# A change to a kernel

A Trainium2 kernel in raw Bass. Each change is traced through the code before it is run; then its result is given, and at the end why.

## The inputs

From the reference program:

~~~python
D_MODEL = 1024
BATCH = 1
SEQ = 256
DEPTH = 2
CHUNK = 64
N_META = 16
CONV_WIDTH = 31
POOL_WINDOWS = (2, 4, 8, 16)
N_POOL_GROUPS = len(POOL_WINDOWS)
POOL_GROUP = D_MODEL // N_POOL_GROUPS
D_FF = 2816
N_EXPERTS = 8
TOP_K = 2
D_FF_EXPERT = 3584
N_MIX_A = (DEPTH + 1) // 2
N_MIX_B = DEPTH // 2
N_DENSE = (DEPTH + 1) // 2
N_MOE = DEPTH // 2
RMS_EPS = 1e-6
LN_EPS = 1e-5
DEPTH_2 = 1
HEAD_DIM = 64
NSA_HEADS = 8
NSA_KV_GROUPS = 2
NSA_HPG = NSA_HEADS // NSA_KV_GROUPS
NSA_WIDTH = NSA_HEADS * HEAD_DIM
NSA_KV_WIDTH = NSA_KV_GROUPS * HEAD_DIM
CMP_LEN = 32
CMP_STRIDE = 16
CMP_HIDDEN = 2 * HEAD_DIM
SLC_BLOCK = 64
SLC_TOPN = 16
WINDOW = 512
MOBA_HEADS = 8
MOBA_WIDTH = MOBA_HEADS * HEAD_DIM
MOBA_BLOCK = 256
MOBA_TOPK = 3
TOTAL_HEADS = NSA_HEADS + MOBA_HEADS
Q_CHUNK = 32
COL_WIDTHS = (NSA_WIDTH, 6 * NSA_KV_WIDTH, 3 * NSA_HEADS, NSA_WIDTH, 3 * MOBA_WIDTH, MOBA_WIDTH, 2 * D_MODEL)
DEPTH_3 = 1
LRU_W = 256
LRU_BLOCKS = 4
LRU_BLOCK_W = LRU_W // LRU_BLOCKS
def setup_inputs(seed=0):
    out = dict(first_inputs(seed))
    for name, value in second_inputs(seed + 1).items():
        if name != "x":
            out[name + "_2"] = value
    for name, value in third_inputs(seed + 2).items():
        if name != "x":
            out[name + "_3"] = value
    return out
def setup_inputs(seed=0):
    import zlib
    import numpy as np
    out = dict(_drawn_inputs(seed))
    spreads = {}
    factors = {'cmp_pe_k_2': 8.0,
     'norm_mix_g_3': 5.151,
     'lru_ba_3': 26.22,
     'lru_bx_3': 8.0,
     'mlstm_ig_b_3': 64.0,
     'norm_ffn_g_3': 5.549,
     'final_norm_g_3': 7.673}
    for name, (base, spread) in spreads.items():
        noise = np.random.default_rng([zlib.crc32(name.encode()), seed]).standard_normal(out[name].shape)
        drawn = base * np.exp(spread * noise) if base else spread * noise
        out[name] = __import__('jax').numpy.asarray(drawn.astype(out[name].dtype))
    for name, factor in factors.items():
        out[name] = (out[name] * factor).astype(out[name].dtype)
    return out
~~~

## The kernel

This version passes the check below. Parts that the changes do not touch are left out, as marked.

~~~python
from contextlib import ExitStack
import numpy as np
import concourse.bass as bass
from concourse import mybir
F32 = mybir.dt.float32
U32 = mybir.dt.uint32
I32 = mybir.dt.int32
ALU = mybir.AluOpType
ACT = mybir.ActivationFunctionType
AX = mybir.AxisListType
P = 128
D = 1024
KD = D // P
META = 16
SEQ = 256
T0 = META + SEQ
CONVW = 31
FF = 2816
KF = FF // P
E_FF = 3584
KE = E_FF // P
NE = 8
CAP = 80
MAX_ITEMS = NE + 2 * SEQ // CAP
WIDE = 256
CH = 12
RING = 7
PE_TAPS = 16
NEG = -1.0e30
EPS = 1e-6
LN_EPS = 1e-5
CMP_N = 15
VECS = [
# ... lines 34 to 40 left out
VOFF = {}
NV = 0
# ... lines 43 to 45 left out
STAGES = [
# ... lines 47 to 51 left out
BOFF = {}
NBLK = 0
# ... lines 54 to 57 left out
MOE_BLK = KE * KD + 4 * KE
MOE_CH = MOE_BLK // CH
assert MOE_BLK % CH == 0 and MOE_CH % RING == 0
C_MOE = BOFF["moe"] // CH
C_POST = C_MOE + NE * MOE_CH
AHEAD = RING - 1
N_POST = -(-(-(-NBLK // CH) - C_POST - AHEAD) // RING) * RING + AHEAD
NCH = C_POST + N_POST
def nsa_slope(g, p):
    return float(np.float32(2.0 ** (-8.0 * (2 * (4 * g + p) + 1) / 16)))
def moba_slope(h):
    return float(np.float32(2.0 ** (-8.0 * (2 * h + 2) / 16)))
def program(nc, w_stream, vec_in, h_in, out):
    with ExitStack() as ctx:
        def sb(name, shape, dt=F32):
            return ctx.enter_context(nc.sbuf_tensor(name, shape, dt))
        def sem(name):
            return ctx.enter_context(nc.semaphore(name))
        ps = ctx.enter_context(nc.psum_tensor("ps", [P, 8, 512], F32))
# ... lines 77 to 88 left out
        ident = sb("ident", [P, P])
# ... lines 90 to 100 left out
        iota_cap = sb("iota_cap", [P, CAP])
        iota16 = sb("iota16", [P, 16])
        def vcol(name, j=0, n=1, rows=P):
            return vec[0:rows, VOFF[name] + j:VOFF[name] + j + n]
# ... lines 105 to 111 left out
        x_tok = big[:, 2560:2560 + 2 * D].rearrange("p (t d) -> p t d", t=2)
        x_item = big[:, 4608:4608 + KD * CAP].rearrange("p (k c) -> p k c", k=KD)
        y_item = big[:, 5248:5248 + KD * CAP].rearrange("p (k c) -> p k c", k=KD)
        hid_item = big[:, 0:KE * CAP].rearrange("p (k c) -> p k c", k=KE)
        y_tok = big[:, 5888:5888 + D]
        pick = big[:, 6912:6912 + 2 * CAP].rearrange("p (t c) -> p t c", t=2)
        pick2 = big[:, 7072:7072 + 2 * CAP].rearrange("p (t c) -> p t c", t=2)
        wpick = big[:, 7232:7232 + 2 * CAP].rearrange("p (t c) -> p t c", t=2)
        wpick2 = big[:, 7392:7392 + 2 * CAP].rearrange("p (t c) -> p t c", t=2)
        w_row = big[:, 7552:7552 + SEQ]
# ... lines 122 to 133 left out
        gap = small[:, 48:64].rearrange("p (t e) -> p t e", t=2)
# ... lines 135 to 142 left out
        at12 = small[:, 248:252]
# ... lines 144 to 171 left out
        S = {}
# ... lines 173 to 202 left out
        QA, KC, VC, KS, KW, ZA, QB, KB, ZB, MG = 0, 4, 5, 6, 7, 8, 12, 16, 20, 24
# ... lines 204 to 206 left out
        def taken(taker, stage, p):
            return S[f"{stage}_{taker[p]}"], taker[:p + 1].count(taker[p])
        @block.sync
        def _(sp):
            def slot(c):
                return ring[:, c % RING, :]
# ... lines 213 to 247 left out
        def _(pe):
# ... lines 249 to 251 left out
            def claim(b):
                if b in bank_owner:
                    pe.wait_ge(*bank_owner.pop(b))
            def block_of(b):
                c = b // CH
                first = c != at_chunk[0]
                if first:
# ... lines 259 to 262 left out
                    elif c < C_POST + AHEAD:
                        pe.wait_ge(moe_landed[c % RING], items[0] * (16 * (MOE_CH // RING)) + 16)
                    else:
                        pe.wait_ge(post_landed[c % RING], 16 * ((c - C_POST - AHEAD) // RING + 1))
                return ring[:, c % RING, (b % CH) * WIDE:(b % CH + 1) * WIDE], first
            def begun(first, mm):
                if first:
                    mm.then_inc(pre_begun if at_chunk[0] < C_MOE else post_begun, 1)
            def pair(b0, kt, src, t, bank, done, inputs=None):
                claim(bank)
                claim(bank + 1)
                for k in range(kt):
# ... lines 275 to 277 left out
                    for half in range(2):
# ... lines 279 to 282 left out
                        if k == kt - 1:
                            mm.then_inc(done, 1)
            def token_pair(b0, src, bank, done):
                claim(bank)
                claim(bank + 1)
                for k in range(KD):
                    w, first = block_of(b0 + k)
                    for t in range(2):
                        mm = pe.matmul(ps[:, bank + t, 0:WIDE], src[:, k, t * P:(t + 1) * P], w,
                                       start=(k == 0), stop=(k == KD - 1))
                        if t == 0:
                            begun(first, mm)
                        if k == KD - 1:
                            mm.then_inc(done, 1)
            def sum_squares(i, t):
                for k in range(KD):
                    pe.wait_ge(S["sq_ready"], 8 * i + k + 1)
                    mm = pe.matmul(ps[:, 7, 0:t], ones[:, 0:P], sq[:, k, 0:t], start=(k == 0), stop=(k == KD - 1))
                mm.then_inc(S["sum_done"], 1)
            def after_norm(i):
                return lambda k: pe.wait_ge(S["normed"], 8 * i + k + 1)
            pe.wait_ge(S["consts_ready"], 1)
            pe.wait_ge(S["vec_landed"], 16)
            sum_squares(0, T0)
            def conv_tile(j):
                pe.wait_ge(S["glu_done"], j + 1)
                pe.wait_ge(S["diag_ready"], PE_TAPS * (j + 1))
                claim(6)
                for tap in range(PE_TAPS):
                    mm = pe.matmul(ps[:, 6, 0:T0], diag[:, j % 2, tap, :], conv_u[:, j, tap:tap + T0],
                                   start=(tap == 0), stop=(tap == PE_TAPS - 1))
                mm.then_inc(S["conv_done"], 1)
                bank_owner[6] = (S["conv_ready"], j + 1)
            for j in range(8):
                b = 2 * (j % 3)
                pair(BOFF["pw1"] + j * KD, KD, lambda k: hn[:, k, :], T0, b, S["pw1_done"],
                     after_norm(0) if j == 0 else None)
                bank_owner[b] = (S["glu_done"], j + 1)
# ... lines 321 to 329 left out
            for j in range(4):
                b = 2 * (j % 3)
                pair(BOFF["pw2"] + j * KD, KD, lambda k: sq[:, k, :], T0, b, S["pw2_done"],
                     (lambda k: pe.wait_ge(S["ln_silu"], k + 1)) if j == 0 else None)
                bank_owner[b] = (S["h1_ready"], 2 * j + 1)
                bank_owner[b + 1] = (S["h1_ready"], 2 * j + 2)
            def ffn(n, norm_i, t, hidden, b_in, b_out):
                sum_squares(norm_i, t)
                for p in range(KF):
                    b = 2 * (p % 3)
                    pair(b_in + p * KD, KD, lambda k: hn[:, k, 0:t], t, b, S["ffn_gu"],
                         after_norm(norm_i) if p == 0 else None)
                    bank_owner[b] = (S["ffn_sig"], n * KF + p + 1)
                    bank_owner[b + 1] = (S["ffn_hid"], n * KF + p + 1)
                for j in range(4):
                    b = 2 * (j % 3)
                    pair(b_out + j * KF, KF, lambda k: hidden[:, k, 0:t], t, b, S["ffn_down"],
                         (lambda k: pe.wait_ge(S["ffn_hid"], n * KF + k + 1)) if j == 0 else None)
                    bank_owner[b] = (S["ffn_out"], 8 * n + 2 * j + 1)
                    bank_owner[b + 1] = (S["ffn_out"], 8 * n + 2 * j + 2)
            ffn(0, 2, T0, hid0, BOFF["ffn0_in"], BOFF["ffn0_out"])
            sum_squares(3, T0)
            for g in range(4):
                b = 2 * (g % 3)
                pe.wait_ge(S["pooled"], g + 1)
                pair(BOFF["pool"] + 2 * g, 2, lambda k: sq256[:, 2 * g + k, :], SEQ, b, S["pool_done"])
                bank_owner[b] = (S["x_ready"], 2 * g + 1)
                bank_owner[b + 1] = (S["x_ready"], 2 * g + 2)
# ... lines 358 to 364 left out
            pe.wait_ge(S["chosen"], 1)
            pe.matmul(ps[:, 6, 16:24], upto[:, :], hot[:, 0, :], start=True, stop=True)
            pe.matmul(ps[:, 6, 24:32], ones[:, 0:P], hot[:, 0, :], start=True, stop=False)
            pe.matmul(ps[:, 6, 24:32], upto[:, :], hot[:, 1, :], start=False, stop=True)
            pe.matmul(ps[:, 6, 32:40], ones[:, 0:P], hot[:, 0, :], start=True, stop=False)
            pe.matmul(ps[:, 6, 32:40], ones[:, 0:P], hot[:, 1, :], start=False, stop=True)\
              .then_inc(S["ranks_done"], 1)
            pe.wait_ge(S["x_ready"], 8)
            for t in range(2):
                for k in range(KD):
                    mm = pe.transpose(ps[:, 2 * t + k // 4, (k % 4) * P:(k % 4 + 1) * P],
                                      hn[:, k, t * P:(t + 1) * P], ident[:, :])
                mm.then_inc(S["xt_done"], 1)
            bank_owner.clear()
            pe.wait_ge(S["xt_ready"], 2)
            assert at_chunk[0] == C_MOE - 1
            pe.wait_ge(S["table_ready"], 1)
            items.append(pe.value_load(table[0:1, 16:17], min_val=NE, max_val=MAX_ITEMS))
            with pe.Fori(0, items[0]) as i:
                blk = [0, -1]
                def moe_block():
                    b, blk[0] = blk[0], blk[0] + 1
                    c = b // CH
                    first = c != blk[1]
                    blk[1] = c
                    s = (C_MOE + c) % RING
                    if first:
                        pe.wait_ge(moe_landed[s], i * (16 * (MOE_CH // RING)) + 16 * (c // RING + 1))
                    return ring[:, s, (b % CH) * WIDE:(b % CH + 1) * WIDE], first
                def moe_pair(kt, src, bank, done):
                    for k in range(kt):
                        w, first = moe_block()
                        for half in range(2):
                            mm = pe.matmul(ps[:, bank + half, 0:CAP], w[:, half * P:half * P + P], src[:, k, :],
                                           start=(k == 0), stop=(k == kt - 1))
                            if half == 0 and first:
                                mm.then_inc(moe_begun, 1)
                            if k == kt - 1:
                                mm.then_inc(done, 1)
                pe.wait_ge(S["picks_ready"], i + 1)
                pe.wait_ge(S["moe_out"], i * 4 + 1)
                for k in range(KD):
                    for t in range(2):
                        mm = pe.matmul(ps[:, k // 4, (k % 4) * CAP:(k % 4 + 1) * CAP],
                                       x_tok[:, t, k * P:(k + 1) * P], pick[:, t, :], start=(t == 0), stop=(t == 1))
                mm.then_inc(S["pick_done"], 1)
                for t in range(2):
                    mm = pe.transpose(ps[0:CAP, 2, t * P:(t + 1) * P], wpick[:, t, :], ident[:, :])
                mm.then_inc(S["wt_done"], 1)
                pe.wait_ge(S["pick_ready"], i + 1)
                for p in range(KE):
                    if p == 1:
                        pe.wait_ge(S["wt_ready"], i + 1)
                    if p >= 3:
                        pe.wait_ge(S["moe_sig"], i * KE + (p - 2))
                        pe.wait_ge(S["moe_hid"], i * KE + (p - 2))
                    moe_pair(KD, x_item, 2 * (p % 3), S["moe_gu"])
                pe.wait_ge(S["moe_hid"], i * KE + KE)
                for j in range(4):
                    if j == 3:
                        pe.wait_ge(S["moe_y"], i * 4 + 1)
                    moe_pair(KE, hid_item, 2 * (j % 3), S["moe_down"])
                for j in range(4):
                    pe.wait_ge(S["moe_y"], i * 4 + (j + 1))
                    for k in (2 * j, 2 * j + 1):
                        mm = pe.transpose(ps[0:CAP, 6 + k // 4, (k % 4) * P:(k % 4 + 1) * P], y_item[:, k, :],
                                          ident[:, :])
                    if j % 2:
                        mm.then_inc(S["moe_yt_done"], 1)
                for k in range(KD):
                    if k % 4 == 0:
                        pe.wait_ge(S["moe_yt"], i * 2 + (k // 4 + 1))
                    mm = pe.matmul(ps[:, k // 2, (k % 2) * SEQ:(k % 2 + 1) * SEQ], y_tok[0:CAP, k * P:(k + 1) * P],
                                   w_row[0:CAP, :], start=True, stop=True)
                    if k % 2:
                        mm.then_inc(S["moe_sum"], 1)
            at_chunk[0] = C_POST - 1
            pe.wait_ge(S["moe_all"], 1)
            sum_squares(5, SEQ)
            sum_squares(6, SEQ)
            for p in range(23):
                b = 2 * (p % 3)
                if p < 20:
                    pair(BOFF["w_in2"] + p * KD, KD, lambda k: hn256[:, k, :], SEQ, b, S["in2_done"],
                         after_norm(6) if p == 0 else None)
                else:
                    token_pair(BOFF["w_in2"] + p * KD, hn256, b, S["in2_done"])
                bank_owner[b] = bank_owner[b + 1] = taken(taker2, "in2", p)
            for t in range(2):
                for k in range(KD):
                    mm = pe.matmul(ps[:, 6, t * 24:(t + 1) * 24], hn256[:, k, t * P:(t + 1) * P],
                                   vcol("w_gates", k * 24, 24), start=(k == 0), stop=(k == KD - 1))
            mm.then_inc(S["gl_done"], 1)
            pe.wait_ge(S["in2_act"], taker2.count("act"))
            pe.wait_ge(S["in2_dve"], taker2.count("dve"))
            bank_owner.clear()
            for kv in range(2):
                src = proj[:, KC + kv, :]
                pe_off = VOFF["pev" if kv else "pek"]
                for l in range(32):
                    w, first = block_of(BOFF["cmp"] + 16 * kv + l // 2)
                    for g in range(2):
                        lo = 64 * g
                        lw = w[lo:lo + 64, (l % 2) * P:(l % 2) * P + P]
                        mm = pe.matmul(ps[:, 2 * kv + g, 0:CMP_N], lw,
                                       src[lo:lo + 64, l:l + 16 * (CMP_N - 1) + 1:16],
                                       start=(l == 0), stop=(l == 31))
                        begun(g == 0 and l % 2 == 0 and first, mm)
# ... lines 473 to 475 left out
            for kv in range(2):
                pe.wait_ge(S["cmp_h_ready"], 2 * kv + 2)
                for g in range(2):
                    hidc = cmp_h[:, 2 * kv + g, 0:CMP_N]
                    if kv == 0:
                        mm = pe.matmul(ps[64 * g:64 * g + 64, 6, 64:64 + CMP_N], vcol("w2k", 0, 64), hidc,
                                       start=True, stop=True)
                    else:
                        mm = pe.matmul(ps[0:CMP_N, 7, 64 * g:64 * g + 64], hidc, vcol("w2v", 0, 64),
                                       start=True, stop=True)
            mm.then_inc(S["cmp_kv_done"], 1)
            pe.wait_ge(S["cmp_kv_ready"], 2)
            pe.wait_ge(S["gates_ready"], 1)
            def scores(s):
# ... lines 490 to 493 left out
                for p in range(4):
                    bank = 2 * (s % 2) + p % 2
                    if kind == "nsa":
                        lo = 64 * g
# ... lines 498 to 500 left out
                    else:
# ... lines 502 to 504 left out
                        key = proj[lo:lo + 64, KB + hd // 2, 0:n]
                    mm = pe.matmul(ps[:, bank, (p // 2) * 256:(p // 2) * 256 + n], q, key, start=True, stop=True)
                mm.then_inc(S["score_done"], 1)
            def turn(s):
                j, kind, i, g, br = subs[s]
                pe.wait_ge(S["prob_ready"], s + 1)
                for kt in range(turns[s]):
                    u = turns_before[s] + kt
                    if u >= 2:
                        pe.wait_ge(S["turned"], u - 1)
                    for p in range(4):
                        if br == "cmp":
                            mm = pe.transpose(ps[0:CMP_N, 4 + u % 2, p * P:(p + 1) * P],
                                              soft[:, s % 2, p, 0:CMP_N], ident[:, :])
                        else:
                            mm = pe.transpose(ps[:, 4 + u % 2, p * P:(p + 1) * P],
# ... lines 521 to 640 left out
            for hd in range(4):
                lo = 64 * (hd % 2)
                pe.wait_ge(S["ml_p"], hd + 1)
                for bank, lws in ((6, (v3[:, 0, 64 * hd:64 * hd + 64], v3[:, 1, 64 * hd:64 * hd + 64])),
                                  (7, (ones[:, 0:64], ones[:, 0:64]))):
                    o = ps[lo:lo + 64, bank, (hd // 2) * SEQ:(hd // 2 + 1) * SEQ]
                    pe.matmul(o, lws[0], sb_w[:, hd, 0:SEQ], start=True, stop=False)
                    mm = pe.matmul(o[:, P:SEQ], lws[1], sb_w[:, hd, SEQ:3 * P], start=False, stop=True)
            mm.then_inc(S["ml_nd_done"], 1)
            pe.wait_ge(S["lru_in"], 1)
# ... lines 651 to 663 left out
            for j in range(4):
                b = 2 * (j % 3)
                pair(BOFF["w_o3"] + j * KD, KD, lambda k: hn256[:, k, :], SEQ, b, S["wo3_done"])
                bank_owner[b] = (S["x3_ready"], 2 * j + 1)
                bank_owner[b + 1] = (S["x3_ready"], 2 * j + 2)
# ... lines 669 to 673 left out
        def _(act):
            steps = [0]
            def step(ins):
                steps[0] += 1
                ins.then_inc(S["act_step"], 1)
                act.wait_ge(S["act_step"], steps[0])
            def norm(i, src, t, ready):
                for k in range(KD):
                    ready(k)
                    act.activation(sq[:, k, 0:t], src[:, k, 0:t], ACT.Square).then_inc(S["sq_ready"], 1)
                act.wait_ge(S["var_ready"], i + 1)
                act.activation(var[:, 0:t], var[:, 0:t], ACT.Sqrt).then_inc(S["std_ready"], 1)
            act.dma_start(h[:, :, :], h_in).then_inc(S["h_landed"], 16)
            act.dma_start(vec[:, :], vec_in).then_inc(S["vec_landed"], 16)
            act.wait_ge(S["h_landed"], 16)
            norm(0, h, T0, lambda k: None)
            act.wait_ge(S["vec_landed"], 16)
            for j in range(8):
# ... lines 692 to 694 left out
                act.activation(gate_sb[:, j % 2, :], ps[:, 2 * (j % 3) + 1, 0:T0], ACT.Sigmoid,
                               bias=vcol("b_pw1", 8 + j)).then_inc(S["glu_sig"], 1)
            norm(1, conv_y, T0, lambda k: act.wait_ge(S["xc_ready"], k + 1))
            for k in range(KD):
                act.wait_ge(S["normed"], 8 * 1 + k + 1)
                act.activation(sq[:, k, :], conv_y[:, k, :], ACT.Silu, bias=vcol("ln_b", k)).then_inc(S["ln_silu"], 1)
            norm(2, h, T0, lambda k: act.wait_ge(S["h1_ready"], max(k + 1, 8)))
            def ffn(n, t):
                for p in range(KF):
                    act.wait_ge(S["ffn_gu"], n * 2 * KF + 2 * p + 2)
                    if p >= 2:
                        act.wait_ge(S["ffn_hid"], n * KF + p - 1)
                    act.activation(gate_sb[:, p % 2, 0:t], ps[:, 2 * (p % 3), 0:t], ACT.Silu).then_inc(S["ffn_sig"], 1)
            ffn(0, T0)
            norm(3, h, T0, lambda k: act.wait_ge(S["ffn_out"], k + 1))
            norm(4, x, SEQ, lambda k: act.wait_ge(S["x_ready"], 8))
            act.wait_ge(S["gap_ready"], 1)
            act.activation(gap[:, :, 1:2], gap[:, :, 0:1], ACT.Exp).then_inc(S["gap_exp"], 1)
            for t in range(2):
                act.wait_ge(S["xt_done"], t + 1)
                act.activation(x_tok[:, t, :].rearrange("p (b c) -> p b c", b=2), ps[:, 2 * t:2 * t + 2, :], ACT.Copy)\
                   .then_inc(S["xt_ready"], 1)
            act.wait_ge(S["table_ready"], 1)
            items = act.value_load(table[0:1, 16:17], min_val=NE, max_val=MAX_ITEMS)
            with act.Fori(0, items) as i:
                act.wait_ge(S["wt_done"], i + 1)
                act.activation(w_row[0:CAP, :], ps[0:CAP, 2, 0:SEQ], ACT.Copy).then_inc(S["wt_ready"], 1)
                for p in range(KE):
                    act.wait_ge(S["moe_gu"], i * (2 * KE) + (2 * p + 2))
                    if p >= 2:
                        act.wait_ge(S["moe_hid"], i * KE + (p - 1))
                    act.activation(gate_sb[:, p % 2, 0:CAP], ps[:, 2 * (p % 3), 0:CAP], ACT.Silu)\
                       .then_inc(S["moe_sig"], 1)
                for j in range(4):
                    act.wait_ge(S["moe_down"], i * 8 + (2 * j + 2))
                    b = 2 * (j % 3)
                    act.activation(y_item[:, 2 * j:2 * j + 2, :], ps[:, b:b + 2, 0:CAP], ACT.Copy)\
                       .then_inc(S["moe_y"], 1)
            norm(5, x, SEQ, lambda k: act.wait_ge(S["moe_all"], 1))
            norm(6, x, SEQ, lambda k: act.wait_ge(S["normed"], 8 * 5 + k + 1))
            for p in range(20):
                if taker2[p] != "act":
                    continue
                act.wait_ge(S["in2_done"], 2 * p + 2)
                b = 2 * (p % 3)
                act.activation(proj[:, 2 * p:2 * p + 2, :], ps[:, b:b + 2, 0:SEQ],
                               ACT.Silu if 2 * p < MG else ACT.Sigmoid).then_inc(S["in2_act"], 1)
            act.wait_ge(S["gl_done"], 1)
            act.activation(gates, ps[:, 6, 0:48], ACT.Sigmoid).then_inc(S["gates_ready"], 1)
            act.wait_ge(S["cmp_pe_ready"], 1)
            for kv in range(2):
                act.wait_ge(S["cmp_pe_ready"], kv + 1)
                for g in range(2):
                    act.activation(cmp_h[:, 2 * kv + g, 0:CMP_N], ps[:, 2 * kv + g, 0:CMP_N], ACT.Silu,
                                   bias=cmp_pe[:, kv:kv + 1]).then_inc(S["cmp_h_ready"], 1)
            def exps(s):
                j, kind, i, g, br = subs[s]
                act.wait_ge(S["s_ready"], s + 1)
                n = CMP_N if br == "cmp" else (i + 1) * P
                for p in range(4):
                    ins = act.activation(soft[:, s % 2, p, 0:n], soft[:, s % 2, p, 0:n], ACT.Exp,
                                         bias=stats[:, s % 2, 1, p:p + 1], accum_out=stats[:, s % 2, 2, p:p + 1])
                ins.then_inc(S["exp_ready"], 1)
            def copies(s):
                j, kind, i, g, br = subs[s]
                for kt in range(turns[s]):
                    u = turns_before[s] + kt
                    act.wait_ge(S["turn_done"], u + 1)
                    if j >= 1:
                        act.wait_ge(S["pv_done"], j)
                    rows_n = CMP_N if br == "cmp" else P
                    act.activation(probT[0:rows_n, prob_slot[br] + kt, :], ps[0:rows_n, 4 + u % 2, :], ACT.Copy)\
                       .then_inc(S["turned"], 1)
            exps(0)
            for s in range(len(subs)):
                if s + 1 < len(subs):
                    exps(s + 1)
                copies(s)
            norm(7, zo, SEQ, lambda k: act.wait_ge(S["wo2_ready"], k + 1))
            norm(8, x, SEQ, lambda k: act.wait_ge(S["normed"], 8 * 7 + k + 1))
            for p in range(19):
                if taker3[p] != "act":
# ... lines 777 to 818 left out
            act.activation(lru_t[:, 0, :, :], ps[:, 7, :].rearrange("p (k t) -> p k t", k=2), ACT.Abs)\
               .then_inc(S["fl_ready"], 1)
            norm(9, x, SEQ, lambda k: act.wait_ge(S["x3_ready"], k + 1))
            ffn(1, SEQ)
            norm(10, x, SEQ, lambda k: act.wait_ge(S["ffn_out"], 8 + k + 1))
        @block.vector
        def _(dve):
            steps = [0]
            def step(ins):
                steps[0] += 1
                ins.then_inc(S["dve_step"], 1)
                dve.wait_ge(S["dve_step"], steps[0])
            def inverse_root(i, t, eps):
                dve.wait_ge(S["sum_done"], i + 1)
                dve.tensor_scalar(var[:, 0:t], ps[:, 7, 0:t], 1.0 / D, eps, ALU.mult, ALU.add)\
                   .then_inc(S["var_ready"], 1)
                dve.wait_ge(S["std_ready"], i + 1)
                step(dve.reciprocal(rstd[:, 0:t], var[:, 0:t]))
            def norm(i, src, dst, gain, t, eps=EPS):
                inverse_root(i, t, eps)
                for k in range(KD):
                    dve.scalar_tensor_tensor(out=dst[:, k, 0:t], in0=src[:, k, 0:t], scalar=vcol(gain, k),
                                             in1=rstd[:, 0:t], op0=ALU.mult, op1=ALU.mult).then_inc(S["normed"], 1)
# ... lines 842 to 877 left out
            def ffn(n, norm_i, res, gain, t, hidden):
                norm(norm_i, res, hn, gain, t)
                for p in range(KF):
                    dve.wait_ge(S["ffn_sig"], n * KF + p + 1)
                    dve.tensor_tensor(hidden[:, p, 0:t], ps[:, 2 * (p % 3) + 1, 0:t], gate_sb[:, p % 2, 0:t],
                                      ALU.mult).then_inc(S["ffn_hid"], 1)
                for m in range(KD):
                    dve.wait_ge(S["ffn_down"], 8 * n + m + 1)
                    b = 2 * (m // 2 % 3) + m % 2
                    dve.tensor_tensor(res[:, m, 0:t], ps[:, b, 0:t], res[:, m, 0:t], ALU.add)\
                       .then_inc(S["ffn_out"], 1)
# ... lines 889 to 891 left out
            for g in range(4):
                src, width, at = hn[:, 2 * g:2 * g + 2, :], 1, 0
                if g:
                    dve.wait_ge(S["pooled"], g)
                for dst in (pool_a, pool_b, pool_a, pool_b)[:g + 1]:
                    at += width
                    step(dve.tensor_tensor(dst[:, :, at:T0], src[:, :, at:T0], src[:, :, at - width:T0 - width],
                                           ALU.add))
                    src, width = dst, 2 * width
                dve.scalar_tensor_tensor(out=sq256[:, 2 * g:2 * g + 2, :], in0=src[:, :, META:T0],
                                         scalar=1.0 / width, in1=hn[:, 2 * g:2 * g + 2, META:T0],
                                         op0=ALU.mult, op1=ALU.subtract).then_inc(S["pooled"], 1)
# ... lines 904 to 911 left out
            for t in range(2):
                step(dve.max(top[:, t, :], logit[:, t, :]))
                step(dve.max_index(idx_u[:, t, :], top[:, t, :], logit[:, t, :]))
            step(dve.tensor_copy(top_i, idx_u[:, :, :]))
            dve.tensor_tensor(gap[:, :, 0:1], top[:, :, 1:2], top[:, :, 0:1], ALU.subtract)\
               .then_inc(S["gap_ready"], 1)
            dve.wait_ge(S["gap_exp"], 1)
            step(dve.tensor_scalar(gap[:, :, 2:3], gap[:, :, 1:2], 1.0, None, ALU.add))
            step(dve.reciprocal(gap[:, :, 3:4], gap[:, :, 2:3]))
            step(dve.tensor_tensor(gap[:, :, 4:5], gap[:, :, 3:4], gap[:, :, 1:2], ALU.mult))
            for t in range(2):
                dve.tensor_scalar(hot1[:, t, :], iota16[:, 0:NE], top_i[:, t, 0:1], None, ALU.is_equal)
                step(dve.tensor_scalar(hot2[:, t, :], iota16[:, 0:NE], top_i[:, t, 1:2], None, ALU.is_equal))
            dve.tensor_tensor(hot, hot1, hot2, ALU.add).then_inc(S["chosen"], 1)
            dve.wait_ge(S["ranks_done"], 1)
            count = small[:, 252:260]
            step(dve.tensor_copy(count, ps[:, 6, 32:40]))
            step(dve.tensor_scalar(over, count, float(CAP), 1.0, ALU.is_gt, ALU.add))
            for n in range(2, -(-SEQ // CAP)):
                step(dve.scalar_tensor_tensor(out=over, in0=count, scalar=float(n * CAP), in1=over,
                                              op0=ALU.is_gt, op1=ALU.add))
            step(dve.tensor_tensor_scan(ends, ones[:, 0:NE], over, 0.0, ALU.mult, ALU.add))
            step(dve.tensor_scalar(owner, iota16[:, :], ends[:, 0:1], None, ALU.is_ge))
            for e in range(1, NE):
                step(dve.scalar_tensor_tensor(out=owner, in0=iota16[:, :], scalar=ends[:, e:e + 1], in1=owner,
                                              op0=ALU.is_ge, op1=ALU.add))
            step(dve.tensor_copy(table[:, 0:16], owner))
            dve.tensor_copy(table[:, 16:17], ends[:, NE - 1:NE]).then_inc(S["table_ready"], 1)
            step(dve.tensor_tensor(begins, ends, over, ALU.subtract))
            step(dve.tensor_scalar(begins, begins, float(CAP), -1.0, ALU.mult, ALU.add))
            for t in range(2):
                ins = dve.tensor_tensor(place[:, t, :], ps[:, 6, 16 + 8 * t:24 + 8 * t], begins, ALU.add)
            step(ins)
            step(dve.tensor_tensor(hot1, hot1, place, ALU.mult))
            step(dve.tensor_tensor(hot2, hot2, place, ALU.mult))
            dve.tensor_reduce(at12[:, 0:2], hot1, AX.X, ALU.add)
            step(dve.tensor_reduce(at12[:, 2:4], hot2, AX.X, ALU.add))
            def picks():
                for t in range(2):
                    dve.tensor_scalar(pick2[:, t, :], iota_cap[:, :], at12[:, 2 + t:3 + t], None, ALU.is_equal)
                    dve.tensor_scalar(pick[:, t, :], iota_cap[:, :], at12[:, t:t + 1], None, ALU.is_equal)
                    dve.tensor_scalar(wpick2[:, t, :], iota_cap[:, :], at12[:, 2 + t:3 + t], gap[:, t, 4:5],
                                      ALU.is_equal, ALU.mult)
                    ins = dve.tensor_scalar(wpick[:, t, :], iota_cap[:, :], at12[:, t:t + 1], gap[:, t, 3:4],
                                            ALU.is_equal, ALU.mult)
                return ins
            def pick_sums():
                dve.tensor_tensor(pick, pick, pick2, ALU.add)
                return dve.tensor_tensor(wpick, wpick, wpick2, ALU.add)
            step(picks())
            pick_sums().then_inc(S["picks_ready"], 1)
            dve.memset(gap[:, :, 5:6], 0.0).then_inc(S["moe_out"], 1)
            items = dve.value_load(table[0:1, 16:17], min_val=NE, max_val=MAX_ITEMS)
            with dve.Fori(0, items) as i:
                dve.wait_ge(S["pick_done"], i + 1)
                dve.tensor_copy(x_item.rearrange("p (b k) c -> p b (k c)", b=2), ps[:, 0:2, 0:4 * CAP])\
                   .then_inc(S["pick_ready"], 1)
                dve.wait_ge(S["wt_done"], i + 1)
                dve.tensor_scalar(at12, at12, -float(CAP), None, ALU.add).then_inc(S["at_moved"], 1)
                dve.wait_ge(S["at_moved"], i + 1)
                picks().then_inc(S["picks_made"], 1)
                dve.wait_ge(S["picks_made"], i + 1)
                pick_sums().then_inc(S["picks_ready"], 1)
                for p in range(KE):
                    dve.wait_ge(S["moe_sig"], i * KE + (p + 1))
                    dve.tensor_tensor(hid_item[:, p, :], ps[:, 2 * (p % 3) + 1, 0:CAP], gate_sb[:, p % 2, 0:CAP],
                                      ALU.mult).then_inc(S["moe_hid"], 1)
                for n in range(2):
                    dve.wait_ge(S["moe_yt_done"], i * 2 + (n + 1))
                    dve.tensor_copy(y_tok[0:CAP, n * 512:(n + 1) * 512], ps[0:CAP, 6 + n, :]).then_inc(S["moe_yt"], 1)
                for n in range(4):
                    dve.wait_ge(S["moe_sum"], i * 4 + (n + 1))
                    dve.tensor_tensor(x[:, 2 * n:2 * n + 2, :], ps[:, n, :].rearrange("p (k t) -> p k t", k=2),
                                      x[:, 2 * n:2 * n + 2, :], ALU.add).then_inc(S["moe_out"], 1)
            dve.wait_ge(S["moe_out"], items * 4 + 1)
            dve.memset(gap[:, :, 5:6], 0.0).then_inc(S["moe_all"], 1)
            norm(5, x, x, "final_g", SEQ)
            norm(6, x, hn, "pre_g", SEQ)
            for p in range(23):
                if taker2[p] != "dve":
                    continue
                dve.wait_ge(S["in2_done"], 2 * p + 2)
                b = 2 * (p % 3)
                if p >= 20:
                    c = p - 20
                    ins = dve.tensor_copy(vtok[:, :, c * WIDE:(c + 1) * WIDE], ps[:, b:b + 2, 0:SEQ])
                elif QA <= 2 * p < KC or QB <= 2 * p < KB:
                    ins = dve.tensor_scalar(proj[:, 2 * p:2 * p + 2, :], ps[:, b:b + 2, 0:SEQ], 0.125, None, ALU.mult)
                else:
                    ins = dve.tensor_copy(proj[:, 2 * p:2 * p + 2, :], ps[:, b:b + 2, 0:SEQ])
                ins.then_inc(S["in2_dve"], 1)
            for kv in range(2):
                dve.wait_ge(S["cmp_h_done"], kv + 1)
# ... lines 1005 to 1009 left out
            def biased(s):
# ... lines 1011 to 1021 left out
                step(ins)
                step(dve.tensor_reduce(stats[:, s % 2, 0, :], soft[:, s % 2, :, 0:n], AX.X, ALU.max))
                dve.tensor_scalar(stats[:, s % 2, 1, :], stats[:, s % 2, 0, :], -1.0, 1.0e20, ALU.mult, ALU.min)\
                   .then_inc(S["s_ready"], 1)
            def scaled(s):
                j, kind, i, g, br = subs[s]
                dve.wait_ge(S["exp_ready"], s + 1)
                n = CMP_N if br == "cmp" else (i + 1) * P
                step(dve.tensor_scalar(stats[:, s % 2, 3, :], stats[:, s % 2, 2, :], 1.0e-30, None, ALU.max))
                step(dve.reciprocal(stats[:, s % 2, 3, :], stats[:, s % 2, 3, :]))
                if kind == "nsa":
# ... lines 1033 to 1083 left out
            def take3(p):
                dve.wait_ge(S["in3_done"], 2 * p + 2)
                b = 2 * (p % 3)
                if p >= 19:
                    ins = dve.tensor_copy(v3[:, :, (p - 19) * WIDE:(p - 18) * WIDE], ps[:, b:b + 2, 0:SEQ])
                elif 2 * p < L_G:
                    ins = dve.tensor_copy(cin[:, 2 * p:2 * p + 2, 3:3 + SEQ], ps[:, b:b + 2, 0:SEQ])
                elif 2 * p == S_Q:
                    ins = dve.tensor_scalar(proj[:, 2 * p:2 * p + 2, :], ps[:, b:b + 2, 0:SEQ], 0.125, None, ALU.mult)
                else:
                    ins = dve.tensor_copy(proj[:, 2 * p:2 * p + 2, :], ps[:, b:b + 2, 0:SEQ])
                ins.then_inc(S["in3_dve"], 1)
            def conv3(tiles, dst, done):
                for tap in range(4):
                    for n, j in enumerate(tiles):
# ... lines 1099 to 1105 left out
                    if tap < 3:
                        step(ins)
                ins.then_inc(done, 1)
            for p in (0, 1, 2, 5, 6):
                take3(p)
# ... lines 1111 to 1163 left out
            for hd in range(4):
                dve.wait_ge(S["sb_ln"], hd + 1)
                dve.scalar_tensor_tensor(out=sb_lk[:, hd, :], in0=zs[:, hd, :], scalar=0.0, in1=sb_lk[:, hd, :],
                                         op0=ALU.max, op1=ALU.add).then_inc(S["sb_lk"], 1)
            for hd in range(4):
                dve.wait_ge(S["sb_r_done"], hd + 1)
# ... lines 1170 to 1209 left out
        def _(pool):
            steps = [0]
            def step(ins):
                steps[0] += 1
                ins.then_inc(S["pool_step"], 1)
                pool.wait_ge(S["pool_step"], steps[0])
# ... lines 1216 to 1243 left out
            pool.iota(iota16[:, :], pattern=[[1, 16]], base=0, channel_multiplier=0,
                      allow_small_or_imprecise_dtypes=True).then_inc(S["consts_ready"], 1)
            pool.wait_ge(S["vec_landed"], 16)
            for j in range(8):
# ... lines 1248 to 1262 left out
    def blocks(w):
        k, n = w.shape
        return w.reshape(k // P, P, n // WIDE, WIDE).transpose(2, 0, 1, 3).reshape(-1, P, WIDE)
    def beside(a, b):
        k, n = a.shape
        return np.stack([a.reshape(k, n // P, P), b.reshape(k, n // P, P)], 2).reshape(k, 2 * n)
    def by_group(w, axis):
        s = w.shape
        if axis == 1:
            return w.reshape(s[0], 2, 4, 64).transpose(0, 2, 1, 3).reshape(s)
        return w.reshape(2, 4, 64, s[1]).transpose(1, 0, 2, 3).reshape(s)
    def interleave(ws):
        bs = [blocks(w).reshape(4, -1, P, WIDE) for w in ws]
        return np.concatenate(bs, 1).reshape(-1, P, WIDE)
# ... lines 1277 to 1309 left out
        done = 0
# ... lines 1311 to 1322 left out
    def cols(v):
        return v.reshape(-1, P).T
    def taps(w):
        return w.reshape(w.shape[0], -1, P).transpose(2, 1, 0).reshape(P, -1)
    def tall(v):
        o = np.zeros((P, v.shape[1]), np.float32)
        o[:v.shape[0]] = v
        return o
    def rows(w):
        return w.reshape(-1, P, w.shape[1]).transpose(1, 0, 2).reshape(P, -1)
    def twice(v):
        return np.concatenate([v, v], 0)
# ... lines 1335 to 1355 left out
def kernel(**inputs):
    import concourse.bacc as _bacc
    from concourse.bass_utils import run_bass_kernel_spmd as _run
    arrays = _kernel_arrays(inputs)
    nc = _bacc.Bacc("TRN2", target_bir_lowering=False, num_devices=1)
    aps = [nc.dram_tensor(n, v.shape, F32, kind="ExternalInput").ap() for n, v in arrays.items()]
    out = nc.dram_tensor("out", (P, KD, SEQ), F32, kind="ExternalOutput").ap()
    program(nc, *aps, out)
    r = _run(nc, [arrays], core_ids=[0])
    got = np.asarray(r.results[0]["out"])
    return np.ascontiguousarray(got.transpose(2, 1, 0).reshape(1, SEQ, D))
~~~

## The check

Each version is built for the chip and then run in the instruction-level simulator with its race detector on. The run must end, and the outputs must be finite and agree with the reference within bounds. A version can fail by a data race, a semaphore race, a deadlock, NaN or inf, wrong values, a read of memory that it has not written, or a refusal by the build. The simulator fills memory that was never written with NaN and refuses most reads of bytes that still belong to an earlier tile.

## Change 1, to the kernel above

~~~diff
--- before.py
+++ after.py
@@ -380,6 +380,25 @@
             assert at_chunk[0] == C_MOE - 1
             pe.wait_ge(S["table_ready"], 1)
             items.append(pe.value_load(table[0:1, 16:17], min_val=NE, max_val=MAX_ITEMS))
+            def pick_tokens():
+                for k in range(KD):
+                    for t in range(2):
+                        mm = pe.matmul(ps[:, 6 + k // 4, (k % 4) * CAP:(k % 4 + 1) * CAP],
+                                       x_tok[:, t, k * P:(k + 1) * P], pick[:, t, :], start=(t == 0), stop=(t == 1))
+                mm.then_inc(S["pick_done"], 1)
+            def turn_outputs():
+                for k in range(KD):
+                    mm = pe.transpose(ps[0:CAP, 6 + k // 4, (k % 4) * P:(k % 4 + 1) * P], y_item[:, k, :], ident[:, :])
+                    if k % 4 == 3:
+                        mm.then_inc(S["moe_yt_done"], 1)
+            def sum_outputs(n):
+                for k in range(4 * n, 4 * n + 4):
+                    mm = pe.matmul(ps[:, 6 + k % 4 // 2, (k % 2) * SEQ:(k % 2 + 1) * SEQ],
+                                   y_tok[0:CAP, k * P:(k + 1) * P], w_row[0:CAP, :], start=True, stop=True)
+                    if k % 2:
+                        mm.then_inc(S["moe_sum"], 1)
+            pe.wait_ge(S["picks_ready"], 1)
+            pick_tokens()
             with pe.Fori(0, items[0]) as i:
                 blk = [0, -1]
                 def moe_block():
@@ -391,8 +410,10 @@
                     if first:
                         pe.wait_ge(moe_landed[s], i * (16 * (MOE_CH // RING)) + 16 * (c // RING + 1))
                     return ring[:, s, (b % CH) * WIDE:(b % CH + 1) * WIDE], first
-                def moe_pair(kt, src, bank, done):
+                def moe_pair(kt, src, bank, done, inputs=None):
                     for k in range(kt):
+                        if inputs is not None:
+                            inputs(k)
                         w, first = moe_block()
                         for half in range(2):
                             mm = pe.matmul(ps[:, bank + half, 0:CAP], w[:, half * P:half * P + P], src[:, k, :],
@@ -401,44 +422,43 @@
                                 mm.then_inc(moe_begun, 1)
                             if k == kt - 1:
                                 mm.then_inc(done, 1)
-                pe.wait_ge(S["picks_ready"], i + 1)
-                pe.wait_ge(S["moe_out"], i * 4 + 1)
-                for k in range(KD):
-                    for t in range(2):
-                        mm = pe.matmul(ps[:, k // 4, (k % 4) * CAP:(k % 4 + 1) * CAP],
-                                       x_tok[:, t, k * P:(k + 1) * P], pick[:, t, :], start=(t == 0), stop=(t == 1))
-                mm.then_inc(S["pick_done"], 1)
-                for t in range(2):
-                    mm = pe.transpose(ps[0:CAP, 2, t * P:(t + 1) * P], wpick[:, t, :], ident[:, :])
-                mm.then_inc(S["wt_done"], 1)
-                pe.wait_ge(S["pick_ready"], i + 1)
                 for p in range(KE):
+                    if p < 2:
+                        pe.wait_ge(S["moe_y"], i * 4 + (3 + p))
+                    elif p >= 3:
+                        pe.wait_ge(S["moe_sig"], i * KE + (p - 2))
+                        pe.wait_ge(S["moe_hid"], i * KE + (p - 2))
+                    if p == 0:
+                        pe.wait_ge(S["pick_ready"], i + 1)
+                    moe_pair(KD, x_item, 2 * (p % 3), S["moe_gu"])
                     if p == 1:
                         pe.wait_ge(S["wt_ready"], i + 1)
-                    if p >= 3:
-                        pe.wait_ge(S["moe_sig"], i * KE + (p - 2))
-                        pe.wait_ge(S["moe_hid"], i * KE + (p - 2))
-                    moe_pair(KD, x_item, 2 * (p % 3), S["moe_gu"])
-                pe.wait_ge(S["moe_hid"], i * KE + KE)
+                        turn_outputs()
+                    if p == 4:
+                        pe.wait_ge(S["moe_yt"], i * 2 + 2)
+                        sum_outputs(0)
+                    if p == 9:
+                        pe.wait_ge(S["moe_out"], i * 4 + 2)
+                        sum_outputs(1)
+                pe.wait_ge(S["picks_ready"], i + 2)
+                pe.wait_ge(S["moe_out"], i * 4 + 4)
+                pick_tokens()
+                for t in range(2):
+                    mm = pe.transpose(ps[0:CAP, 6 + t, 384:512], wpick[:, t, :], ident[:, :])
+                mm.then_inc(S["wt_done"], 1)
                 for j in range(4):
                     if j == 3:
-                        pe.wait_ge(S["moe_y"], i * 4 + 1)
-                    moe_pair(KE, hid_item, 2 * (j % 3), S["moe_down"])
-                for j in range(4):
-                    pe.wait_ge(S["moe_y"], i * 4 + (j + 1))
-                    for k in (2 * j, 2 * j + 1):
-                        mm = pe.transpose(ps[0:CAP, 6 + k // 4, (k % 4) * P:(k % 4 + 1) * P], y_item[:, k, :],
-                                          ident[:, :])
-                    if j % 2:
-                        mm.then_inc(S["moe_yt_done"], 1)
-                for k in range(KD):
-                    if k % 4 == 0:
-                        pe.wait_ge(S["moe_yt"], i * 2 + (k // 4 + 1))
-                    mm = pe.matmul(ps[:, k // 2, (k % 2) * SEQ:(k % 2 + 1) * SEQ], y_tok[0:CAP, k * P:(k + 1) * P],
-                                   w_row[0:CAP, :], start=True, stop=True)
-                    if k % 2:
-                        mm.then_inc(S["moe_sum"], 1)
+                        pe.wait_ge(S["moe_y"], i * 4 + 5)
+                    moe_pair(KE, hid_item, 2 * ((j + 1) % 3), S["moe_down"],
+                             (lambda k: pe.wait_ge(S["moe_hid"], i * KE + max(k + 1, KE - 2))) if j == 0 else None)
             at_chunk[0] = C_POST - 1
+            pe.wait_ge(S["moe_y"], items[0] * 4 + 4)
+            pe.wait_ge(S["wt_ready"], items[0] + 1)
+            turn_outputs()
+            pe.wait_ge(S["moe_yt"], items[0] * 2 + 2)
+            sum_outputs(0)
+            pe.wait_ge(S["moe_out"], items[0] * 4 + 2)
+            sum_outputs(1)
             pe.wait_ge(S["moe_all"], 1)
             sum_squares(5, SEQ)
             sum_squares(6, SEQ)
@@ -717,17 +737,18 @@
             act.wait_ge(S["table_ready"], 1)
             items = act.value_load(table[0:1, 16:17], min_val=NE, max_val=MAX_ITEMS)
             with act.Fori(0, items) as i:
-                act.wait_ge(S["wt_done"], i + 1)
-                act.activation(w_row[0:CAP, :], ps[0:CAP, 2, 0:SEQ], ACT.Copy).then_inc(S["wt_ready"], 1)
                 for p in range(KE):
                     act.wait_ge(S["moe_gu"], i * (2 * KE) + (2 * p + 2))
                     if p >= 2:
                         act.wait_ge(S["moe_hid"], i * KE + (p - 1))
                     act.activation(gate_sb[:, p % 2, 0:CAP], ps[:, 2 * (p % 3), 0:CAP], ACT.Silu)\
                        .then_inc(S["moe_sig"], 1)
+                act.wait_ge(S["pick_ready"], i + 2)
+                act.activation(w_row[0:CAP, :].rearrange("p (t c) -> p t c", t=2), ps[0:CAP, 6:8, 384:512], ACT.Copy)\
+                   .then_inc(S["wt_ready"], 1)
                 for j in range(4):
                     act.wait_ge(S["moe_down"], i * 8 + (2 * j + 2))
-                    b = 2 * (j % 3)
+                    b = 2 * ((j + 1) % 3)
                     act.activation(y_item[:, 2 * j:2 * j + 2, :], ps[:, b:b + 2, 0:CAP], ACT.Copy)\
                        .then_inc(S["moe_y"], 1)
             norm(5, x, SEQ, lambda k: act.wait_ge(S["moe_all"], 1))
@@ -946,44 +967,63 @@
             step(dve.tensor_tensor(hot2, hot2, place, ALU.mult))
             dve.tensor_reduce(at12[:, 0:2], hot1, AX.X, ALU.add)
             step(dve.tensor_reduce(at12[:, 2:4], hot2, AX.X, ALU.add))
-            def picks():
+            def picks(to, to2, weigh):
                 for t in range(2):
-                    dve.tensor_scalar(pick2[:, t, :], iota_cap[:, :], at12[:, 2 + t:3 + t], None, ALU.is_equal)
-                    dve.tensor_scalar(pick[:, t, :], iota_cap[:, :], at12[:, t:t + 1], None, ALU.is_equal)
-                    dve.tensor_scalar(wpick2[:, t, :], iota_cap[:, :], at12[:, 2 + t:3 + t], gap[:, t, 4:5],
-                                      ALU.is_equal, ALU.mult)
-                    ins = dve.tensor_scalar(wpick[:, t, :], iota_cap[:, :], at12[:, t:t + 1], gap[:, t, 3:4],
-                                            ALU.is_equal, ALU.mult)
+                    if weigh:
+                        dve.tensor_scalar(to2[:, t, :], iota_cap[:, :], at12[:, 2 + t:3 + t], gap[:, t, 4:5],
+                                          ALU.is_equal, ALU.mult)
+                        ins = dve.tensor_scalar(to[:, t, :], iota_cap[:, :], at12[:, t:t + 1], gap[:, t, 3:4],
+                                                ALU.is_equal, ALU.mult)
+                    else:
+                        dve.tensor_scalar(to2[:, t, :], iota_cap[:, :], at12[:, 2 + t:3 + t], None, ALU.is_equal)
+                        ins = dve.tensor_scalar(to[:, t, :], iota_cap[:, :], at12[:, t:t + 1], None, ALU.is_equal)
                 return ins
-            def pick_sums():
-                dve.tensor_tensor(pick, pick, pick2, ALU.add)
-                return dve.tensor_tensor(wpick, wpick, wpick2, ALU.add)
-            step(picks())
-            pick_sums().then_inc(S["picks_ready"], 1)
-            dve.memset(gap[:, :, 5:6], 0.0).then_inc(S["moe_out"], 1)
+            def take_item():
+                dve.tensor_copy(x_item.rearrange("p (b k) c -> p b (k c)", b=2), ps[:, 6:8, 0:4 * CAP])\
+                   .then_inc(S["pick_ready"], 1)
+            step(picks(pick, pick2, False))
+            dve.tensor_tensor(pick, pick, pick2, ALU.add).then_inc(S["picks_ready"], 1)
+            for n in range(4):
+                dve.memset(y_item[:, 2 * n:2 * n + 2, :], 0.0).then_inc(S["moe_y"], 1)
+            dve.memset(w_row[0:CAP, :], 0.0).then_inc(S["wt_ready"], 1)
+            dve.wait_ge(S["pick_done"], 1)
+            take_item()
             items = dve.value_load(table[0:1, 16:17], min_val=NE, max_val=MAX_ITEMS)
+            def take_turned(n, value):
+                dve.wait_ge(S["moe_yt_done"], value)
+                dve.tensor_copy(y_tok[0:CAP, n * 512:(n + 1) * 512], ps[0:CAP, 6 + n, :]).then_inc(S["moe_yt"], 1)
+            def take_sum(n, value):
+                dve.wait_ge(S["moe_sum"], value)
+                dve.tensor_tensor(x[:, 2 * n:2 * n + 2, :], ps[:, 6 + n % 2, :].rearrange("p (k t) -> p k t", k=2),
+                                  x[:, 2 * n:2 * n + 2, :], ALU.add).then_inc(S["moe_out"], 1)
             with dve.Fori(0, items) as i:
-                dve.wait_ge(S["pick_done"], i + 1)
-                dve.tensor_copy(x_item.rearrange("p (b k) c -> p b (k c)", b=2), ps[:, 0:2, 0:4 * CAP])\
-                   .then_inc(S["pick_ready"], 1)
-                dve.wait_ge(S["wt_done"], i + 1)
+                dve.wait_ge(S["wt_ready"], i + 1)
+                picks(wpick, wpick2, True).then_inc(S["picks_made"], 1)
+                dve.wait_ge(S["picks_made"], i * 2 + 1)
+                dve.tensor_tensor(wpick, wpick, wpick2, ALU.add)
                 dve.tensor_scalar(at12, at12, -float(CAP), None, ALU.add).then_inc(S["at_moved"], 1)
                 dve.wait_ge(S["at_moved"], i + 1)
-                picks().then_inc(S["picks_made"], 1)
-                dve.wait_ge(S["picks_made"], i + 1)
-                pick_sums().then_inc(S["picks_ready"], 1)
+                picks(pick, pick2, False).then_inc(S["picks_made"], 1)
+                dve.wait_ge(S["picks_made"], i * 2 + 2)
+                dve.tensor_tensor(pick, pick, pick2, ALU.add).then_inc(S["picks_ready"], 1)
                 for p in range(KE):
                     dve.wait_ge(S["moe_sig"], i * KE + (p + 1))
                     dve.tensor_tensor(hid_item[:, p, :], ps[:, 2 * (p % 3) + 1, 0:CAP], gate_sb[:, p % 2, 0:CAP],
                                       ALU.mult).then_inc(S["moe_hid"], 1)
-                for n in range(2):
-                    dve.wait_ge(S["moe_yt_done"], i * 2 + (n + 1))
-                    dve.tensor_copy(y_tok[0:CAP, n * 512:(n + 1) * 512], ps[0:CAP, 6 + n, :]).then_inc(S["moe_yt"], 1)
-                for n in range(4):
-                    dve.wait_ge(S["moe_sum"], i * 4 + (n + 1))
-                    dve.tensor_tensor(x[:, 2 * n:2 * n + 2, :], ps[:, n, :].rearrange("p (k t) -> p k t", k=2),
-                                      x[:, 2 * n:2 * n + 2, :], ALU.add).then_inc(S["moe_out"], 1)
-            dve.wait_ge(S["moe_out"], items * 4 + 1)
+                    if p == 2:
+                        take_turned(0, i * 2 + 1)
+                        take_turned(1, i * 2 + 2)
+                    if p in (5, 6):
+                        take_sum(p - 5, i * 4 + (p - 4))
+                    if p in (10, 11):
+                        take_sum(p - 8, i * 4 + (p - 7))
+                dve.wait_ge(S["wt_done"], i + 1)
+                take_item()
+            take_turned(0, items * 2 + 1)
+            take_turned(1, items * 2 + 2)
+            for n in range(4):
+                take_sum(n, items * 4 + (n + 1))
+            dve.wait_ge(S["moe_out"], items * 4 + 4)
             dve.memset(gap[:, :, 5:6], 0.0).then_inc(S["moe_all"], 1)
             norm(5, x, x, "final_g", SEQ)
             norm(6, x, hn, "pre_g", SEQ)
~~~

### Trace

1. Hunks in order.
 - PE, before the loop: `pick_tokens` (banks 6 and 7, cols 0:320, `pick_done`), `turn_outputs` (banks 6 and 7, `moe_yt_done`) and `sum_outputs(n)` (banks 6 and 7, `moe_sum`); then a wait on `picks_ready` 1 and one pick.
 - PE `moe_pair`: optional `inputs(k)`.
 - PE loop: item i-1's outputs are turned and summed during item i; the next pick and the weight turn (cols 384:512) precede the down product, whose banks become `2*((j+1)%3)`. A tail drains the last item.
 - ACT: the `w_row` copy moves after the Silus and reads `ps[0:CAP, 6:8, 384:512]`; the `y_item` bank follows the new order.
 - DVE: `picks` is split; `y_item` and `w_row` are zeroed and give `moe_y` 4 and `wt_ready` 1; the takes are interleaved at p = 2, 5, 6, 10, 11; the `moe_out` seed goes.

2. Prologue. DVE makes `pick` for item 0 and raises `picks_ready` to 1, does five memsets, then waits `pick_done` 1. PE waits `table_ready`, `xt_ready` 2 and `picks_ready` 1, then picks. Neither waits on the other in a circle, since `picks_ready` precedes the DVE wait. Bank 6 still held the ranks at cols 16:40; DVE reads them into `count` and `place` before `picks_ready`. `take_item` raises `pick_ready` to 1.

3. Could the memsets hit live bytes? `y_item` is big 5248:5888 and `w_row` is 7552:7808. `x_tok` ends at 4608, `x_item` is 4608:5248, `y_tok` 5888:6912, and the pick buffers run 6912:7552, so no MoE buffer overlaps. The owners of `big` before this phase are declared in left-out lines. PE work up to the ranks is finished, because DVE passed `ranks_done`. The later PE reads up to the pick are `hn`, `ident`, `table`, `x_tok` and `pick`. The printed lines show no clash.

4. Two engines now raise `moe_y`: DVE four times, ACT four per item. Can an ACT increment satisfy the first waits? PE waits 3 at p=0 and 4 at p=1 of item 0. ACT's first increment follows `moe_down` 2, which PE issues after both waits. After item i-1 the count is 4+4i. `wt_ready`: DVE's seed precedes its `pick_ready` 1, and ACT's first increment waits `pick_ready` 2. Both mixes are totally ordered.

5. Banks 0 to 5. Down j=0,1,2,3 uses banks 2, 4, 0, 2. Gate pairs p=25, 26, 27 use 2, 4, 0. At j=0, k=0 PE waits `moe_hid` 28i+26, so p=25 is consumed; by k=27 it waits 28i+28, freeing bank pairs 4 and 0. j=3 reuses bank 2 and waits `moe_y` 4i+5, which is 4 seeds + 4i + ACT's first copy of this item.
   The next item's p=0 needs bank 0, last read by j=2: with i'=i+1, 4i'+3 is the third copy. p=1 needs bank 2: 4i'+4 is the fourth. p=2 needs bank 4: the second copy, implied. Silu p has also ended whenever `moe_hid` p has, as DVE waits `moe_sig`.

6. Banks 6 and 7, item 0. PE waits `pick_ready` 1 at p=0, then after the p=1 pair `wt_ready` 1, and turns zeros. DVE after p=2 waits `moe_yt_done` 1 and 2, reading bank 6 while PE may still write bank 7; those are different banks. PE after p=4 waits `moe_yt` 2, then `sum_outputs(0)`: k=0,1 into bank 6, k=2,3 into bank 7, since `k % 4 // 2` is (k%4)//2. DVE after p=5 waits `moe_sum` 1, after p=6 waits 2. PE after p=9 waits `moe_out` 2, both banks read, and sums k=4..7 into banks 6, 7. DVE after p=10 and 11 waits 3 and 4 with `6 + n % 2` giving 6 and 7 for n=2, 3.

7. Pick at the end of item 0: PE waits `picks_ready` 2 and `moe_out` 4, picks into cols 0:320, then turns `wpick` into cols 384:512 of each bank, which are disjoint. DVE waits `wt_done` 1 and copies `x_item`; ACT reads the same banks only after `pick_ready` 2, so the two readers never share a bank in time. That matters because the Trainium skill's PSUM page counts reads against reads as collisions. The next `turn_outputs` waits `wt_ready` 2, after ACT's read. PE completes matmuls in program order, per the skill's TensorE page, so `wt_done` covers the pick and all earlier reads of `x_item`.

8. A middle item, i=5. PE: `moe_y` 23, 24, `pick_ready` 6, `wt_ready` 6, `moe_yt` 12, `moe_out` 22, `picks_ready` 7, `moe_out` 24, `moe_y` 25. DVE: `wt_ready` 6, `picks_made` 11 and 12, `at_moved` 6, `moe_yt_done` 11 and 12, `moe_sum` 21 to 24, `wt_done` 6. ACT: `pick_ready` 7. Each equals the count its producer reaches: seeds of 1 for `picks_ready`, `pick_ready`, `wt_ready`; none for `moe_yt`, `moe_sum`, `moe_out`, `wt_done`.

9. Deadlock question: does a DVE take block a pair that PE needs first? DVE's take at p=2 needs PE only past p=1. PE at p=4 waits for takes after DVE's p=2, which needs gate p=2, already issued. The p=5 and p=10 takes follow sums issued after p=4 and p=9. PE's p=9 wait needs DVE's p=6 take; DVE reaches it once pair p=6 is done. ACT's wait on `pick_ready` i+2 needs DVE through p=27 and `wt_done`, all ahead of the down product. PE's `moe_y` 4i+5 at j=3 follows `moe_down` of j=0. No cycle appears.

10. Meaning: in loop i `at12` still belongs to item i when `wpick` is made; it is then moved by -CAP and `pick` is made for i+1. `w_row` takes item i's weights after the sums of item i-1, because ACT's wait chain passes `wt_done`. So the outputs of item i meet weights i. The first round adds 0·0, written by memset, so no NaN enters. The pick beyond the last item is copied to `x_item` but never multiplied by weights.

11. DVE self-hazards. Each in-place add follows a `picks_made` wait; `at12` is guarded by `at_moved`. The `wpick` add has no increment, but the Trainium skill calls the VectorE queue strict FIFO, and later DVE instructions wait on its neighbours; `picks_ready` comes from the third instruction group after it, behind the `picks_made` wait. `x` is read and rewritten per item: PE's `moe_out` 4i+4 wait precedes the next `moe_sum`, which DVE waits. `wpick` is rewritten only after `wt_done` i, and `y_tok` only after the sums that read it.

12. Tail, N items: `moe_y` 4N+4, `wt_ready` N+1, two turns raise `moe_yt_done` to 2N+2, `moe_sum` to 4N+4, and `moe_out` to 4N+4, which DVE awaits before `moe_all`. PE waits `moe_all` before bank 7 is used by `sum_squares(5, SEQ)`. `items[0] * 4 + 4` has the same form as the `items * 4 + 1` that it parallels.

13. Operands: `w_row[0:CAP]` viewed as [80, 2, 128] matches the PSUM slice; the transpose of [128, 80] gives [80, 128]; all are fp32 and each matmul stays in one bank. Weight block order inside an item is unchanged, so the ring counts hold.

14. Weighing: no fault stands. The riskiest access is the shared use of banks 6 and 7 by two readers and PE; DVE's `wt_done` i+1 wait, ACT's `pick_ready` i+2 wait and PE's `wt_ready` i+1 wait close it. Residual risk lies in unseen owners of `big` under the new memsets. A pass is forecast.

Verdict before the run: it passes the check (chance of passing: 88 in 100).

### Result

The version passed the check.

## Why change 1 passed

A near version failed with a data race:

~~~text
PsumBankConflict: PSUM bank conflict (core 0): DVE READ(ps) and the earlier PE WRITE(ps) both use PSUM bank 6, partitions 0-31, and nothing orders them: the earlier instruction is PE instruction #1446 and engine DVE is only synchronized with PE instructions through #1445.
Prior Instruction I-2415 :  PE Matmult out=[dt.float32@ps_set+3456:[[4096, 80], [1, 128]]] in=[dt.float32@ident_set:[[128, 128], [1, 128]], dt.float32@big_set+7232:[[12032, 128], [1, 80]]] start_tensor_calc=True stop_tensor_calc=True is_transpose=True tile_size=(128, 128) tile_position=(0, 0) 
[cut]
~~~

From that version to this one:

~~~diff
--- before.py
+++ after.py
@@ -744,5 +744,5 @@
                     act.activation(gate_sb[:, p % 2, 0:CAP], ps[:, 2 * (p % 3), 0:CAP], ACT.Silu)\
                        .then_inc(S["moe_sig"], 1)
-                act.wait_ge(S["wt_done"], i + 1)
+                act.wait_ge(S["pick_ready"], i + 2)
                 act.activation(w_row[0:CAP, :].rearrange("p (t c) -> p t c", t=2), ps[0:CAP, 6:8, 384:512], ACT.Copy)\
                    .then_inc(S["wt_ready"], 1)
@@ -1018,5 +1018,5 @@
                     if p in (10, 11):
                         take_sum(p - 8, i * 4 + (p - 7))
-                dve.wait_ge(S["pick_done"], i + 2)
+                dve.wait_ge(S["wt_done"], i + 1)
                 take_item()
             take_turned(0, items * 2 + 1)
~~~

The tightest place is banks 6 and 7 at the end of each item. PE writes the next pick into columns 0:320, then the two weight transposes into 384:512; DVE and ACT then read the same two banks.

The rule, from the message and the skill's PSUM page, is that a bank is shared by bank and partitions, not by column, so disjoint columns protect nothing. The PSUM page counts read against read as well.

The near version had `dve.wait_ge(S["pick_done"], i + 2)`. That ordered DVE after the pick only. The message names DVE reading bank 6 and PE instruction #1446, a transpose of `big_set+7232` (`wpick`) written at `ps_set+3456`, which is 6 * 512 + 384; DVE was synchronized through #1445.

This version waits `wt_done` at `i + 1`, raised by the last transpose, so `take_item` follows both. ACT's copy then waits `pick_ready` at `i + 2`, raised by `take_item`, so DVE and ACT do not read the banks together. In the near version both could; that pair is not in the printed message (not run). PE returns to the two banks in the next item, through that item's wait on `wt_ready` at its own `i + 1`.

On a chip. No chip run of this version is shown, and a pass in the simulator leaves that open.

The trace in hindsight. The forecast was right. Step 7 decided it: it set out the pick, the transposes, the `wt_done` wait and the `pick_ready` wait, and named the read-against-read rule. No step that bears on the verdict is false. Step 11 is loose in one place: the adds into `pick` and `wpick` inside the loop follow a `picks_made` wait, but the prologue's add into `pick` follows `step(picks(pick, pick2, False))`, a wait on `dve_step`. Step 8's counts recompute for i=5: `moe_y` 23, 24 and 25, `moe_out` 22 and 24, `picks_made` 11 and 12, `moe_sum` 21 to 24, `pick_ready` 7 on ACT. Step 3 rested on left-out owners of `big`; the pass settles that doubt for the checker, and also step 9's search for a cycle. Step 11 leaned on the queue order of VectorE for the `wpick` add; the race detector accepted it.

To carry over. When a change packs two products of PE into the same partitions of one PSUM bank for two different readers, and PE does not wait for the first reader between the two products, check that the first reader waits for the later product and that the second reader waits for the first reader.
